# A change to a kernel

A Trainium2 kernel in raw Bass for eight cores. Each change is traced through the code before it is run; then its result is given, and at the end why.

## The inputs

From the reference program:

~~~python
D_MODEL = 1024
BATCH = 8
SEQ = 2048
DEPTH = 1
DEC_BATCH = 128
DEC_SEQ = 1
GLA_HEADS = 4
GLA_DK = 64
GLA_DV = 128
GLA_QK = GLA_HEADS * GLA_DK
GLA_V = GLA_HEADS * GLA_DV
GLA_RANK = 16
GLA_GATE_TEMP = 16.0
SSD_HEADS = 8
SSD_HEADDIM = 64
SSD_INNER = SSD_HEADS * SSD_HEADDIM
SSD_GROUPS = 2
SSD_STATE = 64
CONV_W = 4
SSD_CONV_DIM = SSD_INNER + 2 * SSD_GROUPS * SSD_STATE
CHUNK = 64
EPS = 1e-6
PROJ_SIZES = (GLA_QK, GLA_QK, GLA_V, GLA_V, GLA_RANK, SSD_INNER, SSD_CONV_DIM, SSD_HEADS, D_MODEL, D_MODEL)
IN_DIM = sum(PROJ_SIZES)
def setup_inputs(seed: int = 0) -> dict:
    key = jax.random.key(seed)
    ks = jax.random.split(key, 20)
    f = jnp.float32
    def nrm(k, shape, s):
        return jax.random.normal(k, shape, f) * s
    dt0 = jnp.exp(jax.random.uniform(ks[12], (DEPTH, SSD_HEADS), f, math.log(1e-3), math.log(1e-1)))
    return {
        'x_prompt': nrm(ks[0], (BATCH, SEQ, D_MODEL), 1.0),
        'x_sample': nrm(ks[1], (DEC_BATCH, DEC_SEQ, D_MODEL), 1.0),
        'state_gla': nrm(ks[2], (DEPTH, DEC_BATCH, GLA_HEADS, GLA_DK, GLA_DV), 1.0),
        'state_ssm': nrm(ks[3], (DEPTH, DEC_BATCH, SSD_HEADS, SSD_HEADDIM, SSD_STATE), 0.5),
        'state_conv': nrm(ks[4], (DEPTH, DEC_BATCH, CONV_W - 1, SSD_CONV_DIM), 1.0),
        'norm_g': 1.0 + nrm(ks[5], (DEPTH, D_MODEL), 0.02),
        'w_in': nrm(ks[6], (DEPTH, D_MODEL, IN_DIM), D_MODEL ** -0.5),
        'w_a2': nrm(ks[7], (DEPTH, GLA_RANK, GLA_QK), GLA_RANK ** -0.5),
        'b_a2': nrm(ks[8], (DEPTH, GLA_QK), 0.1),
        'gla_norm_g': 1.0 + nrm(ks[9], (DEPTH, GLA_V), 0.02),
        'conv_w': nrm(ks[10], (DEPTH, CONV_W, SSD_CONV_DIM), CONV_W ** -0.5),
        'conv_b': nrm(ks[11], (DEPTH, SSD_CONV_DIM), 0.01),
        'dt_bias': dt0 + jnp.log(-jnp.expm1(-dt0)),
        'a_log': jnp.log(jax.random.uniform(ks[13], (DEPTH, SSD_HEADS), f, 1.0, 16.0)),
        'd_skip': 1.0 + nrm(ks[14], (DEPTH, SSD_HEADS), 0.1),
        'ssd_norm_g': 1.0 + nrm(ks[15], (DEPTH, SSD_INNER), 0.02),
        'w_br_gla': nrm(ks[16], (DEPTH, GLA_V, D_MODEL), GLA_V ** -0.5),
        'w_br_ssd': nrm(ks[17], (DEPTH, SSD_INNER, D_MODEL), SSD_INNER ** -0.5),
        'w_out': nrm(ks[18], (DEPTH, D_MODEL, D_MODEL), D_MODEL ** -0.5),
        'final_norm_g': 1.0 + nrm(ks[19], (D_MODEL,), 0.02),
    }
~~~

## The kernel

This version passes the check below. Parts that the changes do not touch are left out, as marked.

~~~python
import numpy as np
from contextlib import ExitStack
from itertools import product
import concourse.bass as bass
import concourse.mybir as mybir
from concourse.bass_utils import run_bass_kernel_spmd
F32 = mybir.dt.float32
BF16 = mybir.dt.bfloat16
AF = mybir.ActivationFunctionType
ALU = mybir.AluOpType
AX = mybir.AxisListType
D = 1024
T = 2048
NS = 16
IN_DIM = 4888
C_Q, C_K, C_V, C_G, C_A, C_Z, C_X, C_DT, C_GA, C_GB = 0, 256, 512, 1024, 1536, 1552, 2064, 2832, 2840, 3864
EPS = 1e-6
SC = 256
NSC = T // SC
NCH = T // 128
# ... lines 21 to 26 left out
    def at(self, *key):
        return self.sem, self.count[key]
    def up(self, *key):
        self.made += self.step
        assert self.count[key] == self.made, (key, self.made)
        return self.sem, self.step
# ... lines 33 to 36 left out
def v4(ap, h):
    return ap.rearrange("p (h i) -> p h i", h=h)
# ... lines 39 to 48 left out
    for cc in range(6):
# ... lines 50 to 97 left out
RING_F, RING_C, RING_T = ring_orders()
def build_program():
# ... lines 100 to 120 left out
    with ExitStack() as st:
        def sb(name, shape, dt):
            return st.enter_context(nc.sbuf_tensor(name, shape, dt))
        def sig(name, *dims, keys=None, step=1):
            return Sig(st.enter_context(nc.semaphore(name)), keys if keys is not None else list(product(*dims)), step)
# ... lines 126 to 131 left out
        ident_f = sb("ident_f", [128, 128], F32)
# ... lines 133 to 143 left out
        pt = st.enter_context(nc.psum_tensor("pt", [128, 1024], BF16))
        banks = [st.enter_context(nc.psum_tensor("pb%d" % i, [128, 512], F32)) for i in range(7)]
# ... lines 146 to 162 left out
        xbc_raw = sb("xbc_raw", [128, 6, SC + 3], F32)
# ... lines 164 to 173 left out
        hT_f = sb("hT_f", [128, 4, 64], F32)
# ... lines 175 to 177 left out
        ccol = sb("ccol", [128, 8], F32)
        decay = sb("decay", [128, 2, 8, 128], BF16)
        scm = sb("scm", [128, 2, 128], BF16)
# ... lines 181 to 186 left out
        yg = sb("yg", [128, 512], BF16)
        sqj = sb("sqj", [128, 512], BF16)
        ogT = sb("ogT", [128, 2, 4, SC], BF16)
# ... lines 190 to 196 stand in the diff
        smpb = sb("smpb", [128, 320], BF16)
        SS, CC, TT, two = range(NSC), range(NCH), range(NCH), range(2)
        k_pool = sig("k_pool", keys=[(n,) for n in ("ones_f", "negh", "tri_f", "ident_f", "mask_bf", "ident_bf")])
        k_zero = sig("k_zero", keys=[(n,) for n in ("S_f", "S_bf", "hT_f", "hpad", "xbc", "qpad", "C0", "C1", "kpad", "Bpad")])
# ... lines 201 to 209 left out
        wname = ["w%d" % c0 for c0, _ in blocks[:11]] + ["wbrg", "wbrs"] + ["w%d" % c0 for c0, _ in blocks[11:]] + ["wout0", "wout1"]
# ... lines 211 to 213 left out
        d_xt = [sig("d_xt%d" % i, range(i, NCH, 2), step=16) for i in two]
# ... lines 215 to 224 left out
        scan = sig("scan", SS)
        ebe = sig("ebe", SS)
        enbe = sig("enbe", SS)
# ... lines 228 to 234 stand in the diff
        carry = sig("carry", SS)
        bxt = sig("bxt", CC); scmm = sig("scmm", CC); amm = sig("amm", CC); kbt = sig("kbt", CC)
        vmm = sig("vmm", CC); gmm = sig("gmm", CC); zmm = sig("zmm", CC)
        kcp = sig("kcp", CC); bcp = sig("bcp", CC); vcp = sig("vcp", CC); gsil = sig("gsil", CC); zsil = sig("zsil", CC)
        scd = sig("scd", CC); xdd = sig("xdd", CC, two); amd = sig("amd", CC); csd = sig("csd", CC)
        xwd = sig("xwd", CC); mgd = sig("mgd", CC)
        omm = sig("omm", CC); kvm = sig("kvm", CC)
        osq = sig("osq", CC); orst = sig("orst", keys=[(c, n) for c in CC for n in ("mean", "pow")]); ogd = sig("ogd", CC)
        sup = sig("sup", keys=[(c, n) for c in CC for n in ("add", "mul")]); scp = sig("scp", CC)
        ymm = sig("ymm", CC); hmm = sig("hmm", CC)
        yxd = sig("yxd", CC); yzd = sig("yzd", CC); ysq = sig("ysq", CC)
        yrst = sig("yrst", keys=[(c, n) for c in CC for n in ("mean", "pow")]); ygd = sig("ygd", CC)
        hup = sig("hup", keys=[(c, n) for c in CC for n in ("mul", "add")]); hcp = sig("hcp", CC)
        ogt = sig("ogt", CC); ogc = sig("ogc", CC); ygt = sig("ygt", CC); ygc = sig("ygc", CC)
        d_xr = [sig("d_xr%d" % i, SS, step=16) for i in two]
        gam = sig("gam", SS, range(8)); brm = sig("brm", SS, range(8))
        gth = sig("gth", SS, range(8)); gmul = sig("gmul", SS, range(8)); mrg = sig("mrg", SS, range(8))
        otm = sig("otm", SS, two, two); res = sig("res", SS, two, two)
        fsq = sig("fsq", SS, two); rstd2 = sig("rstd2", keys=[(s, t, n) for s in SS for t in two for n in ("mean", "pow")])
        fin = sig("fin", SS, two)
        d_yp = [sig("d_yp%d" % i, SS, step=16) for i in two]
        stt_pe = sig("stt_pe", keys=[(n,) for n in ("h", "c0", "c1")])
        stt_dve = sig("stt_dve", keys=[(n,) for n in ("h", "c0", "c1")])
# ... lines 258 to 277 left out
        e_vgz = {n: sig("e_" + n, range(1), step=16) for n in ("v", "g", "z", "u", "dt", "dA", "ba", "a", "buf")}
# ... lines 279 to 286 left out
        for s in SS:
# ... lines 288 to 297 left out
            for ti, h in product(two, two):
# ... lines 299 to 301 left out
        for c in CC:
            freed[("cum", c)] = ccd.at(c)
            freed[("bcu0", c)] = ecu.at(c, 0)
            freed[("bcu1", c)] = ecu.at(c, 1)
# ... lines 306 to 309 left out
            freed[("kv", c)] = sup.at(c, "add")
            freed[("y", c)] = yxd.at(c)
            freed[("h", c)] = hup.at(c, "add")
# ... lines 313 to 324 left out
        freed[("s", "yT")] = p_dve.at("yT1")
        for j in two:
            freed[("s", "ga%d" % j)] = p_act.at("tha%d" % j)
            freed[("s", "gb%d" % j)] = p_act.at("thb%d" % j)
            freed[("s", "brg%d" % j)] = p_dve.at("ga%d" % j)
            freed[("s", "brs%d" % j)] = p_dve.at("gb%d" % j)
        bank_of, before = {}, {}
        for order, ring in ((RING_F, banks[0:3]), (RING_C, banks[3:7]), (RING_T, [pt])):
            n = len(ring)
            for i, key in enumerate(order):
                bank_of[key] = ring[i % n]
                before[key] = freed[order[i - n]] if i >= n else None
        q1, k1, a1, v1 = smp[:, 0:32], smp[:, 32:64], smp[:, 64:96], smp[:, 96:224]
        x2, B2, C2 = smp[:, 0:64], smp[:, 64:128], smp[:, 128:192]
        pacc, g3, z2, y2s, xdt2 = smp[:, 224:352], smp[0:64, 352:480], smp[:, 480:544], smp[:, 544:608], smp[:, 608:672]
# ... lines 340 to 353 left out
        v_s = tg[0:NS, :, :].rearrange("p a b -> p (a b)")
# ... lines 355 to 370 left out
        cst1 = ogT[0:3, 0, :, :].rearrange("p a b -> p (a b)").bitcast(F32)
        cst2 = ygT[0:3, 0, :, :].rearrange("p a b -> p (a b)").bitcast(F32)[:, 0:256]
# ... lines 373 to 381 left out
        def tensor_program(e):
# ... lines 383 to 390 left out
            def mm(out, lhsT, rhs, start, stop):
                return e.matmul(out, lhsT=lhsT, rhs=rhs, start=start, stop=stop)
# ... lines 393 to 444 left out
            def sample(p, i):
                if (p, i) == (0, 0):
                    b = take("s", "xnT")[:, 0:8 * NS].rearrange("p (kc t) -> p kc t", kc=8)
                    e.wait_ge(*p_act.at("xn"))
                    for kc in range(8):
                        ins = e.transpose(b[:, kc, :], xn_s[:, kc * 128:(kc + 1) * 128], ident_bf[0:NS, 0:NS])
# ... lines 451 to 460 left out
                elif (p, i) == (0, 4):
                    s_proj("u1", C_X + 512, 256)
                    b = take("s", "ad")
                    for o0, c0, w in ((0, C_A, 16), (16, C_DT, 8)):
                        for kc in range(8):
                            ins = mm(b[0:NS, o0:o0 + w], xnTs[:, kc, :], w_in_bf[:, kc, c0:c0 + w], kc == 0, kc == 7)
                    ins.then_inc(*p_pe.up("ad"))
                elif (p, i) == (0, 5):
# ... lines 469 to 472 left out
                    for cc in range(6):
                        for kc in range(8):
                            ins = mm(b[:, cc, :], w_in_bf[:, kc, C_X + cc * 128:C_X + (cc + 1) * 128], xnTs[:, kc, :], kc == 0, kc == 7)
                    ins.then_inc(*p_pe.up("xc"))
                elif (p, i) == (0, 6):
# ... lines 478 to 482 left out
                    for cc in range(6):
                        ins = e.transpose(b[:, cc * 48:(cc + 1) * 48], buf_s[:, cc * 128:(cc + 1) * 128], ident_f[0:48, 0:48])
                    ins.then_inc(*p_pe.up("buf"))
                elif (p, i) == (4, 1):
                    b = take("s", "o")
                    e.wait_ge(*p_dve.at("Gr", 7, 3))
                    for dhi in range(2):
                        ins = mm(b[0:64, 0:128], ident_f[:, 64 * dhi:64 * dhi + 64], pacc[:, :], dhi == 0, dhi == 1)
# ... lines 491 to 513 left out
                elif (p, i) == (8, 3):
                    b = take("s", "mT")[:, 0:8 * NS].rearrange("p (kc t) -> p kc t", kc=8)
                    e.wait_ge(*p_pool.at("mrg1"))
                    for kc in range(8):
                        ins = e.transpose(b[:, kc, :], xm[:, kc * 128:(kc + 1) * 128], ident_bf[0:NS, 0:NS])
                    ins.then_inc(*p_pe.up("mT"))
                elif (p, i) == (8, 4):
                    e.wait_ge(*p_dve.at("mT"))
                    for half in range(2):
                        b = take("s", "out%d" % half)
                        for kc in range(8):
                            ins = mm(b[0:NS, :], mTs[:, kc, :], wout[:, kc, half * 512:(half + 1) * 512], kc == 0, kc == 7)
# ... lines 526 to 532 left out
            def x_phase(p):
# ... lines 534 to 553 left out
                if p < NSC:
                    if p == 0:
                        e.wait_ge(*d_wa2.at(0))
                    bv = v4(take("w2", p)[:, :], 2)
# ... lines 558 to 632 left out
            def gate_and_branch(s, m):
                ms = slice(m * 128, (m + 1) * 128)
                b = v4(take("gate", s, m)[:, :], 2)
                for i, c0 in enumerate((C_GA, C_GB)):
                    ins = proj(b[:, i, :], s, c0 + m * 128, 128)
# ... lines 638 to 644 left out
                for i, (w, src) in enumerate(((wbrg, ogT), (wbrs, ygT))):
                    for cc in range(4):
                        ins = mm(b[:, i, :], w[:, cc, ms], src[:, s % 2, cc, :], cc == 0, cc == 3)
                ins.then_inc(*brm.up(s, m))
            def y_phase(p):
                for i in range(8):
# ... lines 651 to 660 left out
                    if p < NSC and i % 4 == 3:
                        b = take("og", c)
                        e.wait_ge(*ogd.at(c))
                        for cc in range(4):
                            ins = e.transpose(b[:, cc * 128:(cc + 1) * 128], og[:, cc * 128:(cc + 1) * 128], ident_bf[:])
                        ins.then_inc(*ogt.up(c))
# ... lines 667 to 673 left out
            e.transpose(banks[6][:, 0:48], stg[:, :], ident_f[0:48, 0:48]).then_inc(*k_prmT.up(0))
# ... lines 675 to 681 left out
            for p in range(NSC):
                x_phase(p)
                if p + 1 < NSC:
                    e.wait_ge(*xnTr.at(2 * p + 3))
                y_phase(p)
            e.wait_ge(*hup.at(NCH - 1, "add"))
            for hh in range(4):
                i = e.transpose(banks[3][0:64, hh * 128:(hh + 1) * 128], hT_f[:, hh, :], ident_f[:, :])
            i.then_inc(*stt_pe.up("h"))
            e.wait_ge(*carry.at(NSC - 1))
            for cc in range(4):
                i = mm(banks[4][0:4, cc * 128:(cc + 1) * 128], xbc_raw[:, cc, 0:4], ident_f[:], True, True)
            i.then_inc(*stt_pe.up("c0"))
            for cc in (4, 5):
                i = mm(banks[5][0:4, (cc - 4) * 128:(cc - 3) * 128], xbc_raw[:, cc, 0:4], ident_f[:], True, True)
            i.then_inc(*stt_pe.up("c1"))
            x_phase(NSC)
            y_phase(NSC)
            x_phase(NSC + 1)
        def scalar_program(e):
            def act(out, in_, func, **kw):
                return e.activation(out=out, in_=in_, func=func, **kw)
            def copy(out, in_):
                return e.activation(out=out, in_=in_, func=AF.Identity)
            def normalise(t):
# ... lines 707 to 715 left out
                act(sm[:, 0:1], ss[:, 0:1], AF.Ln, scale=1.0 / D, bias=EPS).then_inc(*rstd1.up(t, "ln"))
                e.wait_ge(*rstd1.at(t, "ln"))
                act(sm[:, 0:1], sm[:, 0:1], AF.Exp, scale=-0.5).then_inc(*rstd1.up(t, "exp"))
                e.wait_ge(*rstd1.at(t, "exp"))
                act(xn[:], xb[t % 2][:], AF.Identity, scale=sm[:, 0:1]).then_inc(*xns.up(t))
            def ssd_copy(c):
                e.wait_ge(*ygt.at(c))
                copy(ygT[:, c // 2 % 2, :, (c % 2) * 128:(c % 2) * 128 + 128], v4(pt[:, 0:512], 4)).then_inc(*ygc.up(c))
            def conv_copy(s, cc):
# ... lines 725 to 727 left out
                copy(xbc_raw[:, cc, 3:SC + 3], bank_of[("cv", s, cc)][:, 0:SC]).then_inc(*xbcc.up(s, cc))
# ... lines 729 to 736 left out
                    for g in range(2):
                        pr = slice(64 * g, 64 * g + 64)
                        act(Cpad[pb][pr, g, :], cacc[1][pr, :], AF.Silu).then_inc(*csil.up(s, 5 + g))
            def decays(c):
# ... lines 741 to 750 stand in the diff
            def final_square(s, ti):
                e.wait_ge(*res.at(s, ti, 1))
                if s:
# ... lines 754 to 756 left out
            def x_phase(p):
                if p + 1 < NSC:
                    normalise(2 * p + 2)
                if p < NSC:
                    e.wait_ge(*amm_.at(p))
                    copy(alr[:, :], bank_of[("a", p)][0:16, 0:SC]).then_inc(*alrc.up(p))
                if 1 <= p <= NSC:
                    ssd_copy(2 * p - 1)
                if p == 1:
                    e.wait_ge(*e_vgz["g"].at(0))
                    e.wait_ge(*e_vgz["z"].at(0))
                    s_copy(xcs[:, 0:512], "xcA")
                    s_copy(xcs[:, 512:768], "xcB")
                if p < NSC:
                    e.wait_ge(*dtr.at(p))
                    act(dtt[:, :, :], dtt[:, :, :], AF.Exp).then_inc(*dtx.up(p, "e"))
                    if p == 1:
                        e.wait_ge(*p_dve.at("dt"))
                        act(sm[0:NS, 24:32], sm[0:NS, 24:32], AF.Exp).then_inc(*p_act.up("dte"))
                    bv = v4(bank_of[("w2", p)][:, :], 2)
# ... lines 777 to 782 left out
                    if p == 1:
                        e.wait_ge(*e_vgz["u"].at(0))
# ... lines 785 to 788 left out
                    for cc in range(2):
                        act(eb[:, cc, :], bv[:, cc, :], AF.Exp, scale=-1.0, bias=nba2[:, cc:cc + 1]).then_inc(*ebx.up(p, "e%d" % cc))
                    if p == 1:
                        e.wait_ge(*p_dve.at("a2"))
                        act(a_s, a_s, AF.Exp, scale=-1.0).then_inc(*p_act.up("ae"))
# ... lines 794 to 839 left out
            def sample(p, i):
# ... lines 841 to 852 left out
                elif (p, i) == (0, 5):
                    e.wait_ge(*p_pe.at("aT"))
                    copy(alr[0:16, 0:NS], bank_of[("s", "aT")][0:16, 0:NS]).then_inc(*p_act.up("aT"))
# ... lines 856 to 863 left out
                elif (p, i) == (4, 1):
                    e.wait_ge(*p_pe.at("o"))
                    act(o3s, bank_of[("s", "o")][0:64, 0:128], AF.Identity, scale=0.125).then_inc(*p_act.up("o"))
# ... lines 867 to 880 left out
                elif (p, i) == (8, 5):
                    e.wait_ge(*p_dve.at("out1"))
                    act(sqf, xs2, AF.Square, accum_out=ss[0:NS, 2:3]).then_inc(*p_act.up("fsq"))
            def gate_tanh(p, i):
# ... lines 885 to 892 stand in the diff
                    c = 2 * p + i // 4
                    sl = slice((c % 2) * 128, (c % 2) * 128 + 128)
                    chunk, gates = p < NSC, 1 <= p <= NSC
                    if chunk and i % 4 == 0:
# ... lines 897 to 899 left out
                        copy(kpad_diag, pt[:, 0:256].rearrange("p (c h d) -> p c h d", c=2, h=2)).then_inc(*kcp.up(c))
                        if c:
                            e.wait_ge(*hmm.at(c - 1))
                        copy(Bpad_diag, pt[:, 256:384].rearrange("p (g n) -> p g n", g=2)).then_inc(*bcp.up(c))
                        e.wait_ge(*vmm.at(c))
                        copy(vtok[:, :], bank_of[("v", c)][:, :]).then_inc(*vcp.up(c))
# ... lines 906 to 908 left out
                        act(gt[:, :], bank_of[("g", c)][:, :], AF.Silu).then_inc(*gsil.up(c))
                    if chunk and i % 4 == 1:
                        b = bank_of[("o", c)]
# ... lines 912 to 914 left out
                        for h in range(4):
                            ins = act(sqj[:, h * 128:(h + 1) * 128], b[:, h * 128:(h + 1) * 128], AF.Square, accum_out=ss[:, 8 + h:9 + h])
                        ins.then_inc(*osq.up(c))
# ... lines 918 to 920 left out
                        act(zt[:, :], bank_of[("z", c)][:, :], AF.Silu).then_inc(*zsil.up(c))
# ... lines 922 to 932 left out
                    if chunk and i % 4 == 2:
# ... lines 934 to 936 left out
                        for g in range(2):
                            ins = act(sqj[:, g * 256:(g + 1) * 256], yx[:, g * 256:(g + 1) * 256], AF.Square, accum_out=ss[:, 12 + g:13 + g])
# ... lines 939 to 966 left out
        def vector_program(e):
            def tt(out, in0, in1, op):
                return e.tensor_tensor(out=out, in0=in0, in1=in1, op=op)
            def ts(out, in0, s1, s2, op0, op1=None):
                if op1 is None:
                    return e.tensor_scalar(out=out, in0=in0, scalar1=s1, scalar2=None, op0=op0)
                return e.tensor_scalar(out=out, in0=in0, scalar1=s1, scalar2=s2, op0=op0, op1=op1)
            def stt(out, in0, scalar, in1, op0, op1):
                return e.scalar_tensor_tensor(out=out, in0=in0, scalar=scalar, in1=in1, op0=op0, op1=op1)
            def norm_evacuate(t):
# ... lines 977 to 980 left out
                tt(xnT[s % 3][:, :, (t % 2) * 128:(t % 2) * 128 + 128], pt[:, :].rearrange("p (kc t) -> p kc t", kc=8),
                   ng.unsqueeze(2).broadcast_to([128, 8, 128]), ALU.mult).then_inc(*xnTr.up(t))
            def convolve(s, cc):
# ... lines 984 to 990 left out
                ts(a[:, :], xbc_raw[:, cc, 0:SC], cw(0, cc), cb[:, cc:cc + 1], ALU.mult, ALU.add).then_inc(*conv.up(s, cc, 0))
                for w in range(1, 4):
                    e.wait_ge(*conv.at(s, cc, w - 1))
                    stt(a[:, :], xbc_raw[:, cc, w:w + SC], cw(w, cc), a[:, :], ALU.mult, ALU.add).then_inc(*conv.up(s, cc, w))
            def residual(s, ti):
                e.wait_ge(*d_xr[ti].at(s))
                for half in range(2):
                    hs = slice(half * 512, (half + 1) * 512)
                    e.wait_ge(*otm.at(s, ti, half))
                    stt(xb[ti][:, hs], bank_of[("out", s, ti, half)][:, :], 0.5, xb[ti][:, hs], ALU.mult, ALU.add).then_inc(*res.up(s, ti, half))
            def final_scale(s, ti):
                e.wait_ge(*rstd2.at(s, ti, "pow"))
# ... lines 1003 to 1028 stand in the diff
                    tt(dtt[:, :, :], bank_of[("dt", p)][:, 0:16].rearrange("p (t h) -> p t h", t=2),
                       dtb_rep[:, :].unsqueeze(1).broadcast_to([128, 2, 8]), ALU.add).then_inc(*dtr.up(p))
                if p + 1 < NSC:
                    norm_evacuate(2 * p + 2)
                if p < NSC:
                    e.wait_ge(*dtx.at(p, "ln"))
                    tt(latok[:, :, :], dtt[:, :, :], A_rep[:, :].unsqueeze(1).broadcast_to([128, 2, 8]), ALU.mult).then_inc(*la.up(p))
                    if p == 1:
                        e.wait_ge(*p_act.at("dtl"))
                        tt(sm[0:NS, 32:40], sm[0:NS, 24:32], A_rep[0:NS, :], ALU.mult).then_inc(*p_dve.up("dA"))
# ... lines 1039 to 1041 left out
                    for cc in range(2):
                        for ci in range(2):
                            sl = slice(ci * 128, (ci + 1) * 128)
                            i = e.tensor_tensor_scan(out=bpos[:, cc, sl], data0=ones_f[:, :], data1=eb[:, cc, sl], initial=0.0,
                                                     op0=ALU.mult, op1=ALU.add)
                    i.then_inc(*scan.up(p))
                if 2 <= p:
                    residual(p - 2, 0)
# ... lines 1050 to 1056 stand in the diff
                        tt(ktT[:, cc, :], bank_of[("kq", p, cc)][:, 0:SC], enb[:, cc, :], ALU.mult).then_inc(*kqd.up(p, cc))
                    for cc in range(2):
                        e.wait_ge(*kqm.at(p, 2 + cc))
                        for hh in range(2):
                            pr = slice(64 * hh, 64 * hh + 64)
                            i = stt(qpad[pr, 2 * cc + hh, :], bank_of[("kq", p, 2 + cc)][pr, 0:SC], 0.125, eb[pr, cc, :], ALU.mult, ALU.mult)
                        i.then_inc(*kqd.up(p, 2 + cc))
# ... lines 1064 to 1070 stand in the diff
                if p == NSC:
                    s_gate("gb0", gbS[0], "thb0", "brs0")
                if 2 <= p:
                    final_scale(p - 2, 0)
                    final_scale(p - 2, 1)
                if p == 4:
                    e.wait_ge(*e_x2.at(0))
                    ts(xdt2, x2, dtA2[:, 0:1], None, ALU.mult).then_inc(*p_dve.up("xdt"))
            def s_gate(key, gate, tanh, name):
                e.wait_ge(*p_act.at(tanh))
                e.wait_ge(*p_pe.at(name))
                stt(gate, gate, 1.0, bank_of[("s", name)][0:NS, :], ALU.add, ALU.mult).then_inc(*p_dve.up(key))
            def update_gla(k):
# ... lines 1084 to 1086 left out
                for r in range(4):
                    rs = slice(r * 128, (r + 1) * 128)
                    i = stt(S[:, rs], S[:, rs], a1[:, 4 * j + r:4 * j + r + 1], prod[:, rs], ALU.mult, ALU.add)
                i.then_inc(*p_dve.up("Gu", j))
                e.wait_ge(*p_dve.at("Gu", j))
                for r in range(4):
                    rs, q = slice(r * 128, (r + 1) * 128), q1[:, 4 * j + r:4 * j + r + 1]
                    if (j, r) == (0, 0):
                        ts(pacc, S[:, rs], q, None, ALU.mult).then_inc(*p_dve.up("Gr", 0, 0))
                    else:
                        e.wait_ge(*(p_dve.at("Gr", j, r - 1) if r else p_dve.at("Gr", j - 1, 3)))
                        stt(pacc, S[:, rs], q, pacc, ALU.mult, ALU.add).then_inc(*p_dve.up("Gr", j, r))
            def update_ssd(k):
# ... lines 1100 to 1102 left out
                stt(H, H, dtA2[:, 1:2], prod, ALU.mult, ALU.add).then_inc(*p_dve.up("Hu", j))
            def reduce_ssd(k):
                j = k[1]
                e.wait_ge(*p_pool.at("HC", j))
                e.tensor_reduce(out=y2s[:, j * 8:j * 8 + 8], in_=prod.rearrange("p (q n) -> p q n", q=8), axis=AX.X, op=ALU.add).then_inc(*p_dve.up("Hr", j))
            def sample(p, i):
# ... lines 1109 to 1149 left out
                elif (p, i) == (7, 0):
# ... lines 1151 to 1157 left out
                    for j in range(4):
                        pr = slice(32 * j, 32 * j + 32)
                        e.tensor_copy(out=Gm[pr, :].rearrange("p (a b) -> p a b", a=4),
                                      in_=ident_f[pr, pr].unsqueeze(1).broadcast_to([32, 4, 32])).then_inc(*p_dve.up("Gm%d" % j))
                    e.memset(ss[:, 4:6], 0.0).then_inc(*p_dve.up("ss"))
                elif (p, i) == (7, 2):
                    e.wait_ge(*p_pe.at("ssum"))
                    e.tensor_copy(out=ss[:, 6:8], in_=bank_of[("s", "ssum")][:, 0:2]).then_inc(*p_dve.up("ssum"))
# ... lines 1166 to 1168 left out
                elif (p, i) == (7, 5):
                    e.wait_ge(*p_pool.at("yr"))
                    for j in range(2):
                        ts(ynd[:, j * 64:(j + 1) * 64], y2s, sm[:, 4:5], None, ALU.mult).then_inc(*p_dve.up("yn%d" % j))
                elif (p, i) == (7, 7):
                    e.wait_ge(*p_pe.at("yT"))
                    for j in range(2):
                        pr = slice(64 * j, 64 * j + 64)
                        e.tensor_copy(out=ynT3[pr, :, :].rearrange("p (g h) s -> p g h s", g=2),
                                      in_=pt[pr, 0:128].rearrange("p (h j s g) -> p j g h s", h=2, j=2, g=2)[:, j]).then_inc(*p_dve.up("yT%d" % j))
                elif (p, i) == (8, 1):
                    s_gate("gb1", gbS[1], "thb1", "brs1")
                elif (p, i) == (8, 3):
                    e.wait_ge(*p_pe.at("mT"))
                    e.tensor_copy(out=mTs, in_=pt[:, 0:8 * NS].rearrange("p (kc t) -> p kc t", kc=8)).then_inc(*p_dve.up("mT"))
                elif (p, i) == (8, 4):
                    e.wait_ge(*e_xs2.at(0))
                    for half in range(2):
                        hs = slice(half * 512, (half + 1) * 512)
                        e.wait_ge(*p_pe.at("out%d" % half))
                        stt(xs2[:, hs], bank_of[("s", "out%d" % half)][0:NS, :], 0.5, xs2[:, hs], ALU.mult, ALU.add).then_inc(*p_dve.up("out%d" % half))
            def gate_mul(p, i):
                e.wait_ge(*gth.at(p - 1, i))
                e.wait_ge(*brm.at(p - 1, i))
                stt(tg[:, :, :], tg[:, :, :], 1.0, v4(bank_of[("br", p - 1, i)][:, :], 2), ALU.add, ALU.mult).then_inc(*gmul.up(p - 1, i))
            def y_phase(p):
                for i in range(8):
                    c = 2 * p + i // 4
                    if p < NSC:
                        s, ci = p, c % 2
                        sl = slice(ci * 128, (ci + 1) * 128)
                        dc = decay[:, ci, :, :]
                        if i % 4 == 0:
                            b = bank_of[("bx", c)][:, :].rearrange("p (h q) -> p h q", h=8)
                            e.wait_ge(*bxt.at(c))
# ... lines 1204 to 1211 stand in the diff
                            e.wait_ge(*scmm.at(c))
                            tt(scm[:, :, :], bank_of[("sc", c)][:, 0:256].rearrange("p (g i) -> p g i", g=2),
                               mask_bf[:, :].unsqueeze(1).broadcast_to([128, 2, 128]), ALU.mult).then_inc(*scd.up(c))
                            e.wait_ge(*amm.at(c))
                            tt(ATm[:, :, :], v4(bank_of[("a", c, "c")][:, :], 4),
                               mask_bf[:, :].unsqueeze(1).broadcast_to([128, 4, 128]), ALU.mult).then_inc(*amd.up(c))
                            e.wait_ge(*ecu.at(c, 1))
                            for g in range(2):
                                pr = slice(64 * g, 64 * g + 64)
                                ins = tt(CsT[pr, :, :], ecum[ci][pr, :, :], Cpad[s % 2][pr, g, sl].unsqueeze(1).broadcast_to([64, 4, 128]), ALU.mult)
                            ins.then_inc(*csd.up(c))
                        elif i % 4 == 1:
                            e.wait_ge(*dec.at(c, 1))
                            e.wait_ge(*xdd.at(c, 0))
                            if c:
                                e.wait_ge(*hmm.at(c - 1))
                            tt(xw[:, :, :], xdt[:, :, :], dc[:, :, 127:128].broadcast_to([128, 8, 64]), ALU.mult).then_inc(*xwd.up(c))
# ... lines 1229 to 1235 stand in the diff
                                e.wait_ge(*scp.at(c - 1))
                            tt(S_f[:, :, :], S_f[:, :, :], bank_of[("kv", c)][:, 0:256].rearrange("p (c e) -> p c e", c=2), ALU.add).then_inc(*sup.up(c, "add"))
                            e.wait_ge(*sup.at(c, "add"))
                            e.wait_ge(*eblc.at(s))
                            tt(S_f[:, :, :], S_f[:, :, :], ebl[:, :, ci:ci + 1].broadcast_to([128, 2, 128]), ALU.mult).then_inc(*sup.up(c, "mul"))
                        elif i % 4 == 2:
                            b = bank_of[("o", c)]
# ... lines 1243 to 1246 left out
                            for h in range(4):
                                hs = slice(h * 128, (h + 1) * 128)
                                ins = stt(og[:, hs], b[:, hs], sm[:, 8 + h:9 + h], gt[:, hs], ALU.mult, ALU.mult)
                            ins.then_inc(*ogd.up(c))
                            e.wait_ge(*ymm.at(c))
                            e.wait_ge(*xdd.at(c, 1))
                            tt(yx[:, :], bank_of[("y", c)][:, :], yx[:, :], ALU.add).then_inc(*yxd.up(c))
                            if c:
                                e.wait_ge(*hcp.at(c - 1))
                                e.wait_ge(*hup.at(c - 1, "add"))
                            tt(hT_f[:, :, :], hT_f[:, :, :], ecum[ci][:, :, 127:128].broadcast_to([128, 4, 64]), ALU.mult).then_inc(*hup.up(c, "mul"))
                            e.wait_ge(*yxd.at(c))
                            e.wait_ge(*zsil.at(c))
                            tt(yx[:, :], yx[:, :], zt[:, :], ALU.mult).then_inc(*yzd.up(c))
                            e.wait_ge(*hup.at(c, "mul"))
                            e.wait_ge(*hmm.at(c))
                            tt(hT_f[:, :, :], hT_f[:, :, :], bank_of[("h", c)][:, 0:256].rearrange("p (h q) -> p h q", h=4), ALU.add).then_inc(*hup.up(c, "add"))
                        else:
# ... lines 1265 to 1268 left out
                            for g in range(2):
                                gsl = slice(g * 256, (g + 1) * 256)
                                ins = ts(yg[:, gsl], yx[:, gsl], sm[:, 12 + g:13 + g], None, ALU.mult)
                            ins.then_inc(*ygd.up(c))
# ... lines 1273 to 1277 left out
            for n, t in (("S_f", S_f), ("S_bf", S_bf), ("hT_f", hT_f), ("hpad", hpad), ("xbc", xbc_raw), ("qpad", qpad),
# ... lines 1279 to 1281 left out
            e.tensor_copy(out=prm[:], in_=banks[6][:, 0:48]).then_inc(*k_prm.up("prm"))
            e.wait_ge(*k_prm.at("prm"))
            ts(nba2[:], prm[:, 8:10], -1.0, None, ALU.mult).then_inc(*k_prm.up("nba2"))
# ... lines 1285 to 1292 left out
            ts(A_rep[:], A_rep[:], -1.0, None, ALU.mult).then_inc(*k_prm.up("A"))
            e.wait_ge(*k_prm.at("A"))
            for p in range(NSC):
                x_phase(p)
                y_phase(p)
            e.wait_ge(*stt_pe.at("h"))
            e.wait_ge(*ygd.at(NCH - 1))
            e.tensor_copy(out=hout.rearrange("p (g hh) n -> p hh g n", g=2),
                          in_=banks[3][0:64, :].rearrange("p (hh g n) -> p hh g n", hh=4, g=2)).then_inc(*stt_dve.up("h"))
            e.wait_ge(*stt_pe.at("c0"))
            e.tensor_copy(out=cst1, in_=banks[4][0:3, :]).then_inc(*stt_dve.up("c0"))
            e.wait_ge(*stt_pe.at("c1"))
            e.tensor_copy(out=cst2, in_=banks[5][0:3, 0:256]).then_inc(*stt_dve.up("c1"))
            x_phase(NSC)
            y_phase(NSC)
            x_phase(NSC + 1)
        def pool_program(e):
            def final_rstd(s, ti):
                r = sm[:, 40 + ti:41 + ti]
                e.wait_ge(*fsq.at(s, ti))
                if s:
                    e.wait_ge(*fin.at(s - 1, ti))
                e.tensor_scalar(out=r, in0=ss[:, 14 + ti:15 + ti], scalar1=1.0 / D, scalar2=EPS, op0=ALU.mult, op1=ALU.add).then_inc(*rstd2.up(s, ti, "mean"))
                e.wait_ge(*rstd2.at(s, ti, "mean"))
                e.tensor_tensor(out=r, in0=r, in1=negh[:, 0:1], op=ALU.pow).then_inc(*rstd2.up(s, ti, "pow"))
            def x_phase(p):
# ... lines 1319 to 1326 left out
                if p == 1:
# ... lines 1328 to 1330 left out
                    for cc in range(4):
                        e.tensor_scalar(out=wbrg[:, cc, :], in0=wbrg[:, cc, :], scalar1=prm[:, 16 + cc:17 + cc], scalar2=0.0,
                                        op0=ALU.mult, op1=ALU.add).then_inc(*fold.up("g", cc))
                    for cc in range(4):
                        e.tensor_scalar(out=wbrs[:, cc, :], in0=wbrs[:, cc, :], scalar1=prm[:, 20 + cc:21 + cc], scalar2=0.0,
                                        op0=ALU.mult, op1=ALU.add).then_inc(*fold.up("s", cc))
            def s_rstd(names, dst, src, n):
                e.tensor_scalar(out=dst, in0=src, scalar1=1.0 / n, scalar2=EPS, op0=ALU.mult, op1=ALU.add).then_inc(*p_pool.up(*names[0]))
                e.wait_ge(*p_pool.at(*names[0]))
                e.tensor_tensor(out=dst, in0=dst, in1=negh[0:dst.shape[0], 0:1], op=ALU.pow).then_inc(*p_pool.up(*names[1]))
            def sample(p, i):
                ps = pieces(p)
                if i % 2 == 0 and i // 2 < len(ps):
# ... lines 1344 to 1349 left out
                    if k == "G":
                        e.tensor_tensor(out=prod.rearrange("p (d e) -> p d e", d=4), in0=k1[:, 4 * j:4 * j + 4].unsqueeze(2).broadcast_to([128, 4, 128]),
                                        in1=v1.unsqueeze(1).broadcast_to([128, 4, 128]), op=ALU.mult).then_inc(*p_pool.up("kv", j))
# ... lines 1353 to 1641 left out
~~~

## The check

Each version is built for the chip and then run in the instruction-level simulator with its race detector on. The run must end, and the outputs must be finite and agree with the reference within bounds. A version can fail by a data race, a semaphore race, a deadlock, NaN or inf, wrong values, a read of memory that it has not written, or a refusal by the build. The simulator fills memory that was never written with NaN and refuses most reads of bytes that still belong to an earlier tile.

## Change 1, to the kernel above

~~~diff
--- before.py
+++ after.py
@@ -190,7 +190,6 @@
         ygT = sb("ygT", [128, 2, 4, SC], BF16)
         tg = sb("tg", [128, 2, SC], F32)
         yx = sb("yx", [128, 512], F32)
-        diffs = [v4(yx[:, :], 4), tg[:, :, :].rearrange("p a (b c) -> p (a b) c", c=128)]
         mrgT = sb("mrgT", [128, 8, SC], BF16)
         sm = sb("sm", [128, 64], F32)
         smp = sb("smp", [128, 676], F32)
@@ -228,7 +227,7 @@
         eblc = sig("eblc", SS)
         kqm = sig("kqm", SS, range(4)); kqd = sig("kqd", SS, range(4))
         cum = sig("cum", CC); ccd = sig("ccd", CC)
-        bcu = sig("bcu", CC, two); dif = sig("dif", CC, two); dec = sig("dec", CC, two); ecu = sig("ecu", CC, two)
+        bcu = sig("bcu", CC, two); dec = sig("dec", CC, two); ecu = sig("ecu", CC, two)
         cvm = sig("cvm", SS, range(6)); xbcc = sig("xbcc", SS, range(6))
         conv = sig("conv", SS, range(6), range(4))
         csil = sig("csil", SS, range(7))
@@ -741,10 +740,15 @@
                 for g in range(2):
                     pr = slice(64 * g, 64 * g + 64)
                     bv = v4(bank_of[("bcu%d" % g, c)][:, :], 4)
-                    e.wait_ge(*dif.at(c, g))
-                    if c > 1 and g == 0:
-                        e.wait_ge(*ymm.at(c - 2))
-                    act(decay[:, c % 2, 4 * g:4 * g + 4, :], diffs[g], AF.Exp).then_inc(*dec.up(c, g))
+                    e.wait_ge(*bcu.at(c, g))
+                    if g == 0:
+                        e.wait_ge(*ccd.at(c))
+                        if c > 1:
+                            e.wait_ge(*ymm.at(c - 2))
+                    for hh in range(4):
+                        h = 4 * g + hh
+                        i = act(decay[:, c % 2, h, :], bv[:, hh, :], AF.Exp, bias=ccol[:, h:h + 1])
+                    i.then_inc(*dec.up(c, g))
                     if c > 1 and g == 0:
                         e.wait_ge(*hup.at(c - 2, "mul"))
                     act(ecum[c % 2][pr, :, :], bv[pr, :, :], AF.Exp).then_inc(*ecu.up(c, g))
@@ -885,8 +889,10 @@
                 e.wait_ge(*gam.at(p - 1, i))
                 if i:
                     e.wait_ge(*mrg.at(p - 1, i - 1))
-                elif p < NSC:
-                    e.wait_ge(*dec.at(2 * p + 1, 1))
+                elif p > 1:
+                    e.wait_ge(*mrg.at(p - 2, 7))
+                else:
+                    e.wait_ge(*e_vgz["v"].at(0))
                 act(tg[:, :, :], v4(bank_of[("gate", p - 1, i)][:, :], 2), AF.Tanh, scale=0.5).then_inc(*gth.up(p - 1, i))
             def y_phase(p):
                 for i in range(8):
@@ -1003,26 +1009,11 @@
                 if s == 0 and ti == 0:
                     e.wait_ge(*d_fng.at(0))
                 stt(xb[ti][:], xb[ti][:], sm[:, 40 + ti:41 + ti], fng_rep[:], ALU.mult, ALU.mult).then_inc(*fin.up(s, ti))
-            def differences(c):
+            def column(c):
                 e.wait_ge(*cum.at(c))
+                if c:
+                    e.wait_ge(*dec.at(c - 1, 1))
                 ts(ccol[:, :], bank_of[("cum", c)][:, 0:8], -1.0, None, ALU.mult).then_inc(*ccd.up(c))
-                e.wait_ge(*ccd.at(c))
-                if c % 2:
-                    e.wait_ge(*dec.at(c - 1, 0))
-                elif c:
-                    e.wait_ge(*ygd.at(c - 1))
-                for g in range(2):
-                    bv = v4(bank_of[("bcu%d" % g, c)][:, :], 4)
-                    e.wait_ge(*bcu.at(c, g))
-                    if g and c == 2:
-                        e.wait_ge(*e_vgz["v"].at(0))
-                    if g and c % 2:
-                        e.wait_ge(*dec.at(c - 1, 1))
-                    elif g and c > 2:
-                        e.wait_ge(*mrg.at(c // 2 - 2, 7))
-                    for hh in range(4):
-                        i = ts(diffs[g][:, hh, :], bv[:, hh, :], ccol[:, 4 * g + hh:4 * g + hh + 1], 0.0, ALU.add, ALU.min)
-                    i.then_inc(*dif.up(c, g))
             def x_phase(p):
                 if p < NSC:
                     e.wait_ge(*dtm.at(p))
@@ -1050,7 +1041,7 @@
                 if p + 1 < NSC:
                     norm_evacuate(2 * p + 3)
                 if p < NSC:
-                    differences(2 * p)
+                    column(2 * p)
                     e.wait_ge(*enbe.at(p))
                     for cc in range(2):
                         e.wait_ge(*kqm.at(p, cc))
@@ -1064,7 +1055,7 @@
                 if 2 <= p:
                     residual(p - 2, 1)
                 if p < NSC:
-                    differences(2 * p + 1)
+                    column(2 * p + 1)
                 if p == NSC + 1:
                     e.wait_ge(*p_pool.at("fr"))
                     stt(xs2, xs2, sm[0:NS, 2:3], fng_rep[0:NS, :], ALU.mult, ALU.mult).then_inc(*p_dve.up("fin"))
@@ -1204,8 +1195,6 @@
                             if c:
                                 e.wait_ge(*ymm.at(c - 1))
                                 e.wait_ge(*ygd.at(c - 1))
-                            if ci == 0:
-                                e.wait_ge(*dec.at(c + 1, 0))
                             tt(xdt[:, :, :], b, dtt[:, ci, :].unsqueeze(2).broadcast_to([128, 8, 64]), ALU.mult).then_inc(*xdd.up(c, 0))
                             tt(yx[:, :].rearrange("p (h q) -> p h q", h=8), b, dsk_rep[:, :].unsqueeze(2).broadcast_to([128, 8, 64]),
                                ALU.mult).then_inc(*xdd.up(c, 1))
@@ -1229,7 +1218,8 @@
                             e.wait_ge(*xwd.at(c))
                             e.wait_ge(*scd.at(c))
                             for g in range(2):
-                                ins = tt(dc[:, 4 * g:4 * g + 4, :], dc[:, 4 * g:4 * g + 4, :], scm[:, g, :].unsqueeze(1).broadcast_to([128, 4, 128]), ALU.mult)
+                                ins = stt(dc[:, 4 * g:4 * g + 4, :], dc[:, 4 * g:4 * g + 4, :], 1.0, scm[:, g, :].unsqueeze(1).broadcast_to([128, 4, 128]),
+                                          ALU.min, ALU.mult)
                             ins.then_inc(*mgd.up(c))
                             e.wait_ge(*kvm.at(c))
                             if c:
~~~

### Trace

1. Hunks in order.
 - `diffs` goes: the views of `yx` and `tg` as fp32 scratch for the differences.
 - Semaphore family `dif` goes.
 - `decays`: ScalarE waits `bcu`, and at `g == 0` also `ccd`; four Exp instructions per group read the `bcu` bank with `bias=ccol[:, h:h+1]` and write `decay`.
 - `gate_tanh`: for i=0 the wait becomes `mrg.at(p-2, 7)` when p>1, else `e_vgz["v"]`.
 - `differences` becomes `column`: it only writes `ccol`, after a new wait `dec.at(c-1, 1)`. Both calls are renamed.
 - y_phase: the wait `dec.at(c+1, 0)` before `xdt` and `yx` goes.
 - `mgd`: the multiply by `scm` becomes min with 1.0, then multiply.

2. `ccol` handover. It has one [128, 8] buffer. VectorE writes it in `column(c)` and signals `ccd`; ScalarE waits `ccd.at(c)` before its first read. Trips:
 - c=0: no WAR wait is needed, as there is no reader yet.
 - c=1: waits `dec(0,1)`, which comes after all eight Exps of c=0.
 - c=7: waits `dec(6,1)`. c=15: waits `dec(14,1)`.
 
 Does the increment on the last Exp of four cover the first three, and the g=0 Exps? The Trainium skill's PSUM page states that the ScalarE queue is strict FIFO and that engine-attached updates fire on completion. With every Exp ahead of the signalling one, the buffer is covered.

3. The `bcu` banks. `freed[("bcu0", c)] = ecu.at(c, 0)`, and the `ecu` activation follows the four Exps on ScalarE, so PE reuse comes after every read. ScalarE now waits `bcu.at(c, g)` itself, replacing the order carried by `dif`. VectorE no longer reads these banks, so one possible cross-engine bank overlap is gone. The `cum` bank is still freed by `ccd`, after its only printed read.

4. Does the earlier `dec(c-1,1)` wait make a cycle?
 - Even c=2p: `dec(2p-1,1)` belongs to ScalarE's preceding phase and was already required by the old x_phase and y_phase. At p=1 this is `dec(1,1)`, needing `bcu(1,1)` and `ccd(1)`, both from phase 0.
 - Odd c=2p+1: `differences` already waited for `dec(2p,0)` and `dec(2p,1)`, but only after issuing `ccd(2p+1)`. Now `ccd(2p+1)`, and so the release of the `cum` bank, comes later.
 
 The old `ccd(2p+1)` already stood behind `differences(2p)`, hence behind `bcu(2p,1)`. The new extra needs are `ymm(2p-2)` and `hup(2p-2,"mul")`, both from the preceding phase, and ScalarE reaching `decays(2p)`. Ring C's order and that ScalarE stretch are left out. No printed line makes `dec(2p,1)` need `ccd(2p+1)`.

5. `decay` slots. `decays(c)` rewrites slot c%2 after `ymm(c-2)`, for c=2 `ymm(0)`, for c=15 `ymm(13)`. The VectorE reads of that slot are `xwd`, then the in-place `mgd`; whether PE waits `mgd` before its matmul stands in omitted lines, but the guard on this slot is unchanged. The new reader order is intact: VectorE waits `dec.at(c, 1)` before `xw` and `mgd`. `ecum` keeps its `hup(c-2,"mul")` wait.

6. `yx`. Its difference writer and Exp reader are gone, so `dec(c+1,0)` protected nothing that remains there. `xdd(c,1)` still waits `ygd(c-1)`, and `ygd` closes the previous chunk's reads. Did the removed wait order anything else? The csd read still waits `ecu(c,1)`, and the `xw` read still waits `dec(c,1)`. ScalarE work between `ecu(2p,1)` and `dec(2p+1,0)` is partly left out; the Silu-written `Cpad` has its own `csil` signals. No printed access loses its order.

7. `tg`.
 - p=1, i=0: the bytes underlie `v_s`, read out by the "v" DMA; ScalarE now waits `e_vgz["v"]` at 16. The DMA page says the full 16 means all data landed, so the source has been read.
 - p=2, i=0: waits `mrg(0,7)`. p=7: `mrg(5,7)`. p=8 (NSC): `mrg(6,7)`, a wait where the older branch had none.
 - i>0: `mrg(p-1, i-1)` as before.
 
 Could `mrg(p-2,7)` be circular? It follows `gth(p-2,7)`, issued in the preceding ScalarE phase. It is earlier work.

8. Order that `dif` carried transitively. `column(c)` sits at the same VectorE place, so `ccd(c)` still puts ScalarE behind the earlier VectorE instructions. The lost `mrg(p-2,7)` wait on VectorE: for p≥2 `residual(p-2,0)` waits `otm` just ahead, whose PE product needs the merged rows. ScalarE names `mrg` directly. Nothing printed depends on the lost edge.

9. Operand legality. ScalarE reads PSUM fp32 [128,128], takes a [128,1] fp32 SBUF bias and writes bf16 SBUF. The `stt` has two SBUF tensor inputs, both starting at partition 0, shapes [128,4,128] with a zero-step broadcast; the immediate is 1.0. Scalar and tensor counts are legal.

10. Values. Old: exp(min(b_i − cum_j, 0)). New: min(exp(b_i − cum_j), 1). Monotonic exp makes them equal. But `xw` reads `dc[:, :, 127:128]` before the min: column i=127 has a decaying exponent b_127 − cum_j ≤ 0, so at most 1 up to rounding. Good.

11. Can the unclamped Exp overflow? Where i < j the exponent is minus a partial sum of dt·A over as many as 127 tokens. With A up to 16 and dt near 0.1 it can reach 200, beyond fp32's 88, so inf can land in `decay`. The sole printed consumers are column 127 and `mgd`; min(inf, 1) is 1, then times a masked zero gives 0. Without the min, inf times 0 would be NaN; with it no NaN forms. Inf minus inf never occurs, as the `bcu` and `cum` values are finite. The remaining question is whether the run objects to a transient inf in SBUF; the check as worded asks that the outputs be finite.

12. Weighing. Orders and legality close on the printed lines. The riskiest new access is the unclamped Exp into `decay`, closed by `ALU.min` with 1.0 before the mask multiply. A residue is a finiteness check on intermediate writes, and a smaller one is the unseen ring order. The forecast is a pass.

Verdict before the run: it passes the check (chance of passing: 70 in 100).

### Result

The version produced NaN or inf.

~~~text
NonfiniteError: dt.float32@pb4_set+256:[[512, 128], [1, 128]]_acted has 1252 nonfinite elements, 7.6416015625%
~~~

## Trying a fix

Step 11 found it: 1252 of the 128 x 128 results of one Exp over `pb4` at +256, so `hh` = 2, overflow, and the run rejects them before `ALU.min`. The exponent must be clamped before Exp; `Relu` in the bank, after `ecum` is read, needs neither scratch nor VectorE.

~~~diff
--- before.py
+++ after.py
@@ -228,5 +228,5 @@
         kqm = sig("kqm", SS, range(4)); kqd = sig("kqd", SS, range(4))
         cum = sig("cum", CC); ccd = sig("ccd", CC)
-        bcu = sig("bcu", CC, two); dec = sig("dec", CC, two); ecu = sig("ecu", CC, two)
+        bcu = sig("bcu", CC, two); dif = sig("dif", CC, two); dec = sig("dec", CC, two); ecu = sig("ecu", CC, two)
         cvm = sig("cvm", SS, range(6)); xbcc = sig("xbcc", SS, range(6))
         conv = sig("conv", SS, range(6), range(4))
@@ -301,6 +301,6 @@
         for c in CC:
             freed[("cum", c)] = ccd.at(c)
-            freed[("bcu0", c)] = ecu.at(c, 0)
-            freed[("bcu1", c)] = ecu.at(c, 1)
+            freed[("bcu0", c)] = dec.at(c, 0)
+            freed[("bcu1", c)] = dec.at(c, 1)
             freed[("bx", c)] = xdd.at(c, 1)
             freed[("sc", c)] = scd.at(c)
@@ -746,11 +746,14 @@
                         if c > 1:
                             e.wait_ge(*ymm.at(c - 2))
-                    for hh in range(4):
-                        h = 4 * g + hh
-                        i = act(decay[:, c % 2, h, :], bv[:, hh, :], AF.Exp, bias=ccol[:, h:h + 1])
-                    i.then_inc(*dec.up(c, g))
                     if c > 1 and g == 0:
                         e.wait_ge(*hup.at(c - 2, "mul"))
                     act(ecum[c % 2][pr, :, :], bv[pr, :, :], AF.Exp).then_inc(*ecu.up(c, g))
+                    e.wait_ge(*ecu.at(c, g))
+                    for hh in range(4):
+                        h = 4 * g + hh
+                        i = act(bv[:, hh, :], bv[:, hh, :], AF.Relu, scale=-1.0, bias=ccol[:, h:h + 1])
+                    i.then_inc(*dif.up(c, g))
+                    e.wait_ge(*dif.at(c, g))
+                    act(decay[:, c % 2, 4 * g:4 * g + 4, :], bv, AF.Exp, scale=-1.0).then_inc(*dec.up(c, g))
             def final_square(s, ti):
                 e.wait_ge(*res.at(s, ti, 1))
@@ -1014,5 +1017,5 @@
                 if c:
                     e.wait_ge(*dec.at(c - 1, 1))
-                ts(ccol[:, :], bank_of[("cum", c)][:, 0:8], -1.0, None, ALU.mult).then_inc(*ccd.up(c))
+                ts(ccol[:, :], bank_of[("cum", c)][:, 0:8], 1.0, None, ALU.mult).then_inc(*ccd.up(c))
             def x_phase(p):
                 if p < NSC:
~~~

exp(-relu(cum_j - b_i)) equals exp(min(b_i - cum_j, 0)) and cannot overflow. `ecu` orders the `ecum` read before the in-place write, `dif` the write before Exp, and `dec` now frees the bank. The semaphore total returns to the kernel's before the change. Risks are a left-out reader of `ccol`, whose sign changes, a left-out use of `ecu` as the bank's release, and the earlier `hup` wait, which names only preceding-phase work. A pass is likely. Chance of passing: 85 in 100.

The patched version passed the check.

The pass confirms that the exponent clamped before Exp removes the overflow, and that the new order and the sign of `ccol` hold; it was not run on a chip. The patch cures the fault and keeps `diffs` and the VectorE pass away. It brings back the family `dif` and adds a `Relu` pass on ScalarE that rewrites each `bcu` bank; `decay` is now written after `ecum`, and the bank is freed by `dec`. The `ALU.min` in the `mgd` step has become redundant; no run removed it.

## Why change 1 failed

The rule is that an activation's own result must be finite, whatever a later instruction does with it. It comes from the message, which names the activation's result; the check's wording lists "NaN or inf" among the ways to fail. Before the change, `ts(diffs[g]..., 0.0, ALU.add, ALU.min)` held every exponent at or below 0 before the Exp.

On a chip, the printed consumers read column 127, which has no positive exponent, or apply min and then the mask. If the engine writes inf or a large finite value, min yields 1 and the mask 0. A chip would probably be unharmed, but this is not run.

The trace in hindsight. Step 11 did the right arithmetic and then took the check to require only finite outputs: "the check as worded asks that the outputs be finite". The check's list of ways to fail names "NaN or inf" without limiting it to the outputs, so an inf written by an activation can already fail a version. Step 12 then called the unclamped Exp "closed by `ALU.min`", although that instruction comes after the Exp's result is judged, and ranked a finiteness check on intermediate writes as a "residue" beneath the pass.

Step 10's algebra holds in exact arithmetic, but equality of final values does not cover an intermediate that overflows.

The open question of step 4 about ring order did not decide this run, and the patched version passed with the later `ccd` in place.

To carry over. When a clamp moves from before an Exp to after it, bound the unclamped exponent from the input ranges, masked entries included. If it passes about 88 in fp32, a check on intermediates fails even though a later min and mask would restore the value.
